# A change to a kernel

A Trainium2 kernel in raw Bass. Each change is traced through the code before it is run; then its result is given, and at the end why.

## The inputs

From the reference program:

~~~python
D_MODEL = 2048
BATCH = 1
SEQ = 256
DEPTH = 2
RET_HEADS = 4
RET_HEAD_DIM = D_MODEL // 8
RET_V_DIM = D_MODEL // 8
RET_W = RET_HEADS * RET_HEAD_DIM
RET_VW = RET_HEADS * RET_V_DIM
RET_CHUNK = 128
ROPE_BASE = 10000.0
LRU_W = D_MODEL // 2
LRU_BLOCKS = 8
LRU_BW = LRU_W // LRU_BLOCKS
LRU_CONV = 4
LRU_C = 8.0
MOBA_HEADS = 16
MOBA_HEAD_DIM = D_MODEL // MOBA_HEADS
MOBA_W = MOBA_HEADS * MOBA_HEAD_DIM
MOBA_BLOCK = 256
MOBA_TOPK = 3
MOBA_QCHUNK = 32
REL_BUCKETS = 32
REL_MAX_DIST = 128
D_FF = 11 * D_MODEL // 4
FFN_CONV = 3
EPS = 1e-6
EV_IN = 3 * RET_W + RET_VW + 2 * LRU_W
EV_CAT = RET_VW + LRU_W
OD_IN = 3 * MOBA_W
kernel_name = "hybrid_retention_rglru_moba_convffn"
_drawn_inputs = setup_inputs
def setup_inputs(seed: int = 0) -> dict:
    key = jax.random.key(seed)
    ks = jax.random.split(key, 24)
    ne = (DEPTH + 1) // 2
    no = DEPTH // 2
    f32 = jnp.float32
    def nrm(k, shape, fan):
        return jax.random.normal(k, shape, f32) * (fan ** -0.5)
    def gain(k, shape):
        return 1.0 + 0.02 * jax.random.normal(k, shape, f32)
    def small(k, shape):
        return 0.01 * jax.random.normal(k, shape, f32)
    u = jax.random.uniform(ks[11], (ne, LRU_W), f32, minval=0.9, maxval=0.999)
    p = u ** (1.0 / LRU_C)
    lam = jnp.log(p) - jnp.log1p(-p)
    return {
        "x": jax.random.normal(ks[0], (BATCH, SEQ, D_MODEL), f32),
        "norm_mix": gain(ks[1], (DEPTH, D_MODEL)),
        "norm_ffn": gain(ks[2], (DEPTH, D_MODEL)),
        "ev_w_in": nrm(ks[3], (ne, D_MODEL, EV_IN), D_MODEL),
        "ret_norm": gain(ks[4], (ne, RET_VW)),
        "lru_conv_w": nrm(ks[5], (ne, LRU_CONV, LRU_W), LRU_CONV),
        "lru_conv_b": small(ks[6], (ne, LRU_W)),
        "lru_w_a": nrm(ks[7], (ne, LRU_BLOCKS, LRU_BW, LRU_BW), LRU_BW),
        "lru_b_a": small(ks[8], (ne, LRU_W)),
        "lru_w_i": nrm(ks[9], (ne, LRU_BLOCKS, LRU_BW, LRU_BW), LRU_BW),
        "lru_b_i": small(ks[10], (ne, LRU_W)),
        "lru_lambda": lam,
        "ev_w_out": nrm(ks[12], (ne, EV_CAT, D_MODEL), EV_CAT),
        "od_w_in": nrm(ks[13], (no, D_MODEL, OD_IN), D_MODEL),
        "q_norm": gain(ks[14], (no, MOBA_HEAD_DIM)),
        "k_norm": gain(ks[15], (no, MOBA_HEAD_DIM)),
        "od_w_out": nrm(ks[16], (no, MOBA_W, D_MODEL), MOBA_W),
        "rel_bias": 0.1 * jax.random.normal(ks[17], (REL_BUCKETS, MOBA_HEADS), f32),
        "ffn_w_up": nrm(ks[18], (DEPTH, D_MODEL, 2 * D_FF), D_MODEL),
        "ffn_conv_w": nrm(ks[19], (DEPTH, FFN_CONV, 2 * D_FF), FFN_CONV),
        "ffn_conv_b": small(ks[20], (DEPTH, 2 * D_FF)),
        "ffn_w_down": nrm(ks[21], (DEPTH, D_FF, D_MODEL), D_FF),
    }
def setup_inputs(seed=0):
    import zlib
    import numpy as np
    out = dict(_drawn_inputs(seed))
    spreads = {}
    factors = {'norm_ffn': 2.71,
     'ret_norm': 6.013,
     'lru_conv_b': 2.689,
     'lru_b_a': 64.0,
     'lru_b_i': 54.247,
     'q_norm': 8.0,
     'k_norm': 8.0,
     'rel_bias': 26.333,
     'ffn_conv_b': 5.542}
    for name, (base, spread) in spreads.items():
        noise = np.random.default_rng([zlib.crc32(name.encode()), seed]).standard_normal(out[name].shape)
        drawn = base * np.exp(spread * noise) if base else spread * noise
        out[name] = __import__('jax').numpy.asarray(drawn.astype(out[name].dtype))
    for name, factor in factors.items():
        out[name] = (out[name] * factor).astype(out[name].dtype)
    return out
~~~

## The kernel

This version passes the check below. Parts that the changes do not touch are left out, as marked.

~~~python
import numpy as np
import concourse.bass as bass
from concourse import mybir
F32, F32R = mybir.dt.float32, mybir.dt.float32r
ALU, ACT, AX = mybir.AluOpType, mybir.ActivationFunctionType, mybir.AxisListType
P = 128
D = 2048
S = 256
KT = D // P
D_FF = 11 * D // 4
FT = D_FF // P
NB = 512
BT = NB // P
CT = 2
RING = 4
KC = KT // CT
FC = FT // CT
PAIRS = D_FF // NB
OUTB = D // NB
EPS = 1e-6
RET_HEADS, RET_DIM = 4, 256
LRU_TAPS, FFN_TAPS = 4, 3
HEADS, HEAD_DIM = 16, 128
REL_BUCKETS, REL_MAX_DIST = 32, 128
MASKED = -1e30
LOG1P_TERMS = 10
PARAM_FIELDS = [("gain", 4 * KT), ("ret_norm", 8), ("lru_conv_w", LRU_TAPS * 8), ("lru_conv_b", 8),
                ("lru_b_a", 8), ("lru_b_i", 8), ("lru_lambda", 8), ("q_norm", 1), ("k_norm", 1),
                ("ffn_conv_w", 2 * FFN_TAPS * 2 * FT), ("ffn_conv_b", 2 * 2 * FT)]
PARAM_AT = {}
N_PARAMS = 0
# ... lines 32 to 34 left out
EVEN_BLOCKS = [("xl", 0, 4096), ("xl", 1, 4608), ("gl", 0, 5120), ("gl", 1, 5632),
               ("q", 0, 0), ("k", 0, 1024), ("v", 0, 2048), ("g", 0, 3072),
               ("q", 1, 512), ("k", 1, 1536), ("v", 1, 2560), ("g", 1, 3584)]
ODD_BLOCKS = [(kind, i, at * D + i * NB) for i in range(4) for at, kind in enumerate("qkv")]
INB = len(EVEN_BLOCKS)
EVEN_GROUPS = [0, 1, 0, 1, 0, 0, 1, 0, 0, 1, 0, 0]
ODD_GROUPS = [0, 0, 1, 0, 0, 1, 0, 0, 1, 0, 0, 0]
LAYER_BLOCKS = INB + OUTB + 2 * PAIRS + OUTB
LAYER_TURNS = (INB * KC + OUTB * KC + 2 * PAIRS * KC + OUTB * FC) // RING
# ... lines 44 to 62 left out
    def __init__(self, eng, sem):
        self.eng, self.sem, self.base, self.n = eng, sem, 0, 0
    def __call__(self, instruction):
        self.n += 1
        instruction.then_inc(self.sem, 1)
    def sync(self):
        self.eng.wait_ge(self.sem, self.base + self.n)
def spread(ap, n):
    return bass.AP(ap.tensor, ap.offset, [ap.ap[0], [0, n], ap.ap[1]])
def build(nc, x_t, params, w_gates, rope, decay, rel_bias, buckets, identity,
# ... lines 73 to 77 left out
    def place(name, shape, dtype=F32, offset=None):
        size = int(np.prod(shape[1:])) * 4
        if offset is None:
            offset = at[0]
            at[0] += (size + 31) // 32 * 32
        return nc.alloc_sbuf_tensor_at(name, shape, dtype, offset=offset), offset
# ... lines 84 to 86 left out
    x_res, _ = place("x_res", [P, KT, S])
    xs, _ = place("xs", [P, KT, 2, S], F32R)
# ... lines 89 to 91 left out
    buf_g, _ = place("buf_g", [P, BT, S])
# ... lines 93 to 95 left out
    par, _ = place("par", [P, N_PARAMS])
# ... lines 97 to 104 left out
    def work(name, shape, offset=None):
        if offset is None:
            offset = ws[0]
            ws[0] += int(np.prod(shape[1:])) * 4
            assert ws[0] <= act_at + FT * 2 * S * 4, name
        return place(name, shape, F32, offset)
# ... lines 111 to 133 left out
    rel_ext, _ = place("rel_ext", [P, HEADS], F32, act_at)
    bucket_t, _ = place("bucket_t", [P, 3 * P], F32, act_at + 64)
    line, _ = place("line", [P, 3 * P], F32, act_at + 64 + 3 * P * 4)
    bias_line = nc.dram_tensor("bias_line", (HEADS, 3 * P), F32, kind="Internal").ap()
    ps = nc.alloc_psum_tensor("ps", [P, 8, NB], F32)
    def sem(name):
        return nc.alloc_semaphore(name)
    landed = [sem(f"landed{s}") for s in range(RING)]
    hi_ready, lo_ready, chunk_used = sem("hi_ready"), sem("lo_ready"), sem("chunk_used")
    cross_copied, acc_drained, normed = sem("cross_copied"), sem("acc_drained"), sem("normed")
    x_loaded = [sem(f"x_loaded{j}") for j in range(4)]
    const_loaded, work_loaded = sem("const_loaded"), sem("work_loaded")
    consts_set = sem("consts_set")
    xs_hi, xs_lo, squared, ss_added, ss_ready = (
        sem("xs_hi"), sem("xs_lo"), sem("squared"), sem("ss_added"), sem("ss_ready"))
    stat_summed, stat_read, stat_rsq, rstd_ready = sem("stat_summed"), sem("stat_read"), sem("stat_rsq"), sem("rstd_ready")
    dve_step, act_step = sem("dve_step"), sem("act_step")
    tap_first, conv_done, gelu_done = sem("tap_first"), sem("conv_done"), sem("gelu_done")
    prod_ready, act_hi, act_lo = sem("prod_ready"), sem("act_hi"), sem("act_lo")
    lam_abs, lam_exp, lru_c_ready = sem("lam_abs"), sem("lam_exp"), sem("lru_c_ready")
    line_done, line_copied, line_stored = sem("line_done"), sem("line_copied"), sem("line_stored")
# ... lines 155 to 168 left out
    stored = sem("stored")
    def param(name, k=0):
        c = PARAM_AT[name] + k
        return par[:, c:c + 1]
    def tiles(bank, n=4):
        return ps[:, bank:bank + (n + 1) // 2, :].rearrange("p b (u s) -> p (b u) s", s=S)[:, 0:n, :]
    def chunk_end(q, c):
        return RING * q + c + 1
    MIX_ORDER = ([4, 5, 6, 7, 0, 1, 2, 3], list(range(KC)))
# ... lines 178 to 180 left out
    def _(sp):
        def load(w, q, c, cols, rows):
            s = c % RING
            turn = q + c // RING
            if not (isinstance(turn, int) and turn == 0):
                sp.wait_ge(lo_ready, RING * (turn - 1) + s + 1)
            src = w[rows * CT * P:(rows + 1) * CT * P, cols].rearrange("(t p) n -> p t n", p=P)
            sp.dma_start(raw[:, s, :, :], src).then_inc(landed[s], 16)
        for ph in phases:
            l = ph.layer
            for b, (_, _, col) in enumerate(ODD_BLOCKS if l else EVEN_BLOCKS):
                for c in range(KC):
                    load(w_in[l], ph.q_in + 2 * b, c, slice(col, col + NB), c)
            for b in range(OUTB):
                for c in range(KC):
                    load(w_out[l], ph.q_out + 2 * b, c, slice(b * NB, (b + 1) * NB), MIX_ORDER[l][c])
            with sp.Fori(0, PAIRS) as j:
                for half in range(2):
                    for c in range(KC):
                        load(w_up[l], ph.q_up + 4 * j + 2 * half, c, bass.ds(j * NB + half * D_FF, NB), c)
            for b in range(OUTB):
                for c in range(FC):
                    load(w_down[l], ph.q_down, FC * b + c, slice(b * NB, (b + 1) * NB), c)
    @block.gpsimd
    def _(pool):
        nc.gpsimd.memset(ones[:, :], 1.0).then_inc(consts_set, 1)
        pool.wait_ge(consts_set, 1)
        nc.gpsimd.memset(rel_ext[REL_BUCKETS:REL_BUCKETS + 1, :], MASKED).then_inc(consts_set, 1)
        pool.wait_ge(line_copied, 1)
        pool.dma_start(bias_line[:, :], line[0:HEADS, :]).then_inc(line_stored, 16)
        pool.wait_ge(line_stored, 16)
        pool.wait_ge(chunk_used, RING * LAYER_TURNS)
        hankel = bass.AP(bias_line.tensor, 0, [[1, P], [3 * P, HEADS], [1, S]])
        pool.dma_start(bias[:, :, :], hankel).then_inc(bias_loaded, 16)
        for b in range(OUTB):
            pool.wait_ge(acc_drained, phases[1].n_down + b + 1)
            pool.dma_start(out_t[:, b * BT:(b + 1) * BT, :], x_res[:, b * BT:(b + 1) * BT, :]).then_inc(stored, 16)
        pool.wait_ge(stored, 16 * OUTB)
    @block.scalar
    def _(eng):
        act_f = nc.scalar.activation
        step = Steps(eng, act_step)
        for j in range(4):
            eng.dma_start(x_res[:, j * BT:(j + 1) * BT, :], x_t[:, j * BT:(j + 1) * BT, :]).then_inc(x_loaded[j], 16)
            if j == 0:
                eng.dma_start(par[:, :], params).then_inc(const_loaded, 16)
        eng.dma_start(rel_ext[0:REL_BUCKETS, :], rel_bias).then_inc(work_loaded, 16)
        eng.dma_start(bucket_t[0:REL_BUCKETS + 1, :], buckets).then_inc(work_loaded, 16)
        eng.dma_start(gates_w[:, :, :, :], w_gates).then_inc(work_loaded, 16)
        eng.dma_start(rope_t[:, :, :], rope).then_inc(work_loaded, 16)
        eng.dma_start(decay_t[:, :, :], decay).then_inc(work_loaded, 16)
        eng.dma_start(ident[:, :], identity).then_inc(work_loaded, 16)
        def split(q, c):
            s, turn = c % RING, q + c // RING
            eng.wait_ge(landed[s], 16 * (turn + 1))
            if not (isinstance(turn, int) and turn == 0):
                eng.wait_ge(chunk_used, RING * (turn - 1) + s + 1)
            act_f(w_hi[:, s, :, :], raw[:, s, :, :], ACT.Copy).then_inc(hi_ready, 1)
        def copy_cross(n, used, group):
            eng.wait_ge(chunk_used, used)
            if not (isinstance(n, int) and n == 0):
                eng.wait_ge(acc_drained, n)
            act_f(cross[:, :, :], ps[:, 4 * group:4 * group + 4, S:2 * S], ACT.Copy).then_inc(cross_copied, 1)
        def split_x(j, norm):
            for t in range(j * BT, (j + 1) * BT):
                ins = act_f(xs[:, t, 0, :], x_res[:, t, :], ACT.Copy, scale=param("gain", norm * KT + t))
            ins.then_inc(xs_hi, 1)
            if j or norm:
                eng.wait_ge(ss_added, 4 * norm + j)
            act_f(buf_g[:, :, :], x_res[:, j * BT:(j + 1) * BT, :], ACT.Square).then_inc(squared, 1)
        def residual(stage, j, n, used, group, norm):
            if stage == 2:
                copy_cross(n, used, group)
            if stage == 3 and norm is not None:
                eng.wait_ge(acc_drained, n + 1)
                split_x(j, norm)
        def stats(norm):
            eng.wait_ge(stat_read, norm + 1)
            act_f(stat_y, stat_v, ACT.Abs_reciprocal_sqrt).then_inc(stat_rsq, 1)
        def mlp_post(stage, ph, half, j):
            n, k = ph.n_up + 2 * j + half, ph.layer * 2 * PAIRS + 2 * j + half
# ... lines 262 to 271 left out
            if stage == 6 and half == 0:
                eng.wait_ge(conv_done, k + 1)
                act_f(buf_g[:, :, :], buf_g[:, :, :], ACT.Gelu_apprx_tanh).then_inc(gelu_done, 1)
            if stage == 7 and half == 1:
                g = ph.layer * PAIRS + j
                eng.wait_ge(prod_ready, g + 1)
                act_f(act[:, bass.ds(j * BT, BT), 0, :], buf_v[:, :, :], ACT.Copy).then_inc(act_hi, 1)
        def conv_at(layer, tap, half, j, t):
            base = PARAM_AT["ffn_conv_w"] + (layer * FFN_TAPS + tap) * 2 * FT + half * FT + t
            return par[:, bass.ds(base + j * BT, 1)]
        def conv_b_at(layer, half, j, t):
            base = PARAM_AT["ffn_conv_b"] + layer * 2 * FT + half * FT + t
            return par[:, bass.ds(base + j * BT, 1)]
        def lru_conv_first(half):
            eng.wait_ge(normed, half + 1)
            for t in range(BT):
                k = half * BT + t
                ins = act_f(xc[:, k, :], h[:, t, :], ACT.Identity, scale=param("lru_conv_w", (LRU_TAPS - 1) * 8 + k),
                            bias=param("lru_conv_b", k))
            ins.then_inc(xc_first, 1)
# ... lines 292 to 307 left out
        def lru_root(half):
            eng.wait_ge(lru_tanh, half + 1)
            act_f(buf_g[:, :, :], lru_t[:, :, :], ACT.Sqrt, scale=-1.0).then_inc(lru_sqrt, 1)
        def mix_split(k, first_tile, src):
            eng.wait_ge(mix_prod, k + 1)
            if k == 0:
                eng.wait_ge(line_stored, 16)
            act_f(act[:, first_tile:first_tile + BT, 0, :], src, ACT.Copy).then_inc(mix_hi, 1)
        def gelu_branch(half):
            eng.wait_ge(normed, 3 + half)
            act_f(gl_gelu[:, half * BT:(half + 1) * BT, :], h[:, :, :], ACT.Gelu_apprx_tanh).then_inc(gelu_gl, 1)
        def silu_gate(grp):
            eng.wait_ge(normed, (7, 10)[grp])
            act_f(ret_gate[:, :, :], h[:, :, :], ACT.Silu).then_inc(gate_silu, 1)
        def ret_square(grp):
            eng.wait_ge(ret_out, grp + 1)
            act_f(ret_sq[:, :, :], tiles(6), ACT.Square).then_inc(ret_squared, 1)
        def ret_rsqrt(grp):
            eng.wait_ge(ret_stat_read, grp + 1)
            act_f(buf_g[:, 0:2, :], buf_g[:, 2:4, :], ACT.Abs_reciprocal_sqrt).then_inc(ret_rsq, 1)
        def qk_square(i, is_k):
            src = ak if is_k else aq
            eng.wait_ge(normed, phases[1].normed_in + 2 * i + is_k + 1)
            act_f(att_sq[:, :, :], src[:, i % 2, :, :], ACT.Square).then_inc(qk_squared, 1)
        def qk_rsqrt(i, is_k):
            eng.wait_ge(qk_stat_read, 2 * i + is_k + 1)
            act_f(buf_g[:, :, :], buf_v[:, :, :], ACT.Abs_reciprocal_sqrt).then_inc(qk_rsq, 1)
        def exps(i):
            eng.wait_ge(negmax_ready, i + 1)
            for b in range(BT):
                for r, part in enumerate((slice(0, P), slice(P, 3 * P))):
                    k = 2 * b + r
                    ins = act_f(probs[:, b, part], probs[:, b, part], ACT.Exp, bias=small[:, 1, k:k + 1],
                                accum_out=small[:, 2, k:k + 1])
            ins.then_inc(exp_done, 1)
        def copy_turned(i):
            eng.wait_ge(turned, i + 1)
            act_f(probs_t[:, :, :], ps[:, 4:8, 0:3 * P], ACT.Copy).then_inc(turned_copied, 1)
        def att_split(i):
            eng.wait_ge(pv_done, i + 1)
            act_f(act[:, i * BT:(i + 1) * BT, 0, :], tiles(4), ACT.Copy).then_inc(mix_hi, 1)
        def even_post(b, stage):
            ph = phases[0]
# ... lines 351 to 359 left out
                half = (4, 7).index(b)
                mix_split(half, 8 + half * BT, buf_v[:, :, :])
            if b in (3, 4) and stage == 3:
                gelu_branch(b - 3)
            if b in (8, 12) and stage == 3:
                silu_gate((8, 12).index(b))
            if (b, stage) in ((8, 4), (12, 1)):
                ret_square((8, 12).index(b))
            if (b, stage) in ((8, 7), (12, 4)):
                ret_rsqrt((8, 12).index(b))
            if (b, stage) in ((9, 2), (12, 5)):
                grp = (9, 12).index(b)
                mix_split(2 + grp, grp * BT, ret_o[:, :, :])
        def odd_post(b, stage):
            ph = phases[1]
            if stage == 2 and b and ODD_BLOCKS[b - 1][0] != "v":
                copy_cross(ph.n_in + b - 1, RING * (ph.q_in + 2 * b), ODD_GROUPS[b - 1])
            i, kind = b // 3, b % 3
            if b in (4, 7, 10) and stage == 3:
                copy_turned(i - 1)
            if kind in (1, 2):
                if stage == 3:
                    qk_square(i, kind - 1)
                if stage == 5:
                    qk_rsqrt(i, kind - 1)
            if (b, stage) in ((3, 5), (6, 5), (9, 5), (12, 2)):
                exps(i - 1)
            if (b, stage) == (12, 3):
                copy_turned(3)
            if (b, stage) in ((4, 7), (7, 7), (11, 4), (12, 4)):
                att_split((4, 7, 11, 12).index(b))
        eng.wait_ge(const_loaded, 16)
        for ph in phases:
            l = ph.layer
            post = odd_post if l else even_post
            for b in range(INB):
                for c in range(KC):
                    if (l, b, c % 2) == (0, 0, 0):
                        eng.wait_ge(x_loaded[c // 2], 16)
                        split_x(c // 2, 0)
                    split(ph.q_in + 2 * b, c)
                    if b == 0 and l:
                        residual(c, 3, phases[0].n_down + 3, RING * ph.q_in, 1, 2)
                    if (l, b, c) == (0, 0, 5):
                        eng.wait_ge(line_done, 1)
                        act_f(line[0:HEADS, :], ps[0:HEADS, 5, 0:3 * P], ACT.Copy).then_inc(line_copied, 1)
                    if (l, b, c) == (0, 1, 7):
                        eng.wait_ge(lam_abs, 1)
                        act_f(small[:, 1, :], small[:, 0, :], ACT.Exp, scale=-1.0).then_inc(lam_exp, 1)
                    post(b, c)
                    if b == 0 and c == 7:
# ... lines 411 to 442 left out
    def _(pe):
        mm = nc.tensor.matmul
        def chunk_products(q, c, src, kt, group, first, last):
            s, turn = c % RING, q + c // RING
            pe.wait_ge(lo_ready, RING * turn + s + 1)
            for u in range(CT):
                for m in range(BT):
                    bank, cols = 4 * group + m, slice(m * P, (m + 1) * P)
                    rhs = src[:, kt + u, :, :].rearrange("p a s -> p (a s)")
                    mm(ps[:, bank, :], w_hi[:, s, u, cols], rhs, start=first and u == 0, stop=False)
                    ins = mm(ps[:, bank, 0:S], w_lo[:, s, u, cols], rhs[:, 0:S], start=False, stop=last and u == CT - 1)
            ins.then_inc(chunk_used, 1)
        def chunk_values(q, c, group, first, last):
            s, turn = c % RING, q + c // RING
            pe.wait_ge(lo_ready, RING * turn + s + 1)
            for u in range(CT):
                for t in range(2):
                    x_hi, x_lo = (xs[:, CT * (c % KC) + u, a, t * P:(t + 1) * P] for a in range(2))
                    out = ps[:, 4 * group + t, :]
                    mm(out, x_hi, w_hi[:, s, u, :], start=first and u == 0, stop=False)
                    mm(out, x_hi, w_lo[:, s, u, :], start=False, stop=False)
                    ins = mm(out, x_lo, w_hi[:, s, u, :], start=False, stop=last and u == CT - 1)
            ins.then_inc(chunk_used, 1)
        def stats(norm):
            pe.wait_ge(ss_ready, norm + 1)
            mm(ps[:, 4, 0:S], ones[:, :], sumsq[:, :], start=True, stop=True)
            for t in range(2):
                ins = mm(ps[:, 4, S + t:S + t + 1], sumsq[:, t * P:(t + 1) * P], ones[:, 0:1], start=True, stop=True)
            ins.then_inc(stat_summed, 1)
        def lru_gate_products(half):
            pe.wait_ge(xc_ready, half + 1)
            pe.wait_ge(acc_drained, (2, 4)[half])
            for g in range(2):
                for t in range(BT):
                    ins = mm(tiles(4 + 2 * g)[:, t, :], gates_w[:, g, half * BT + t, :], xc[:, half * BT + t, :],
                             start=True, stop=True)
            ins.then_inc(gates_done, 1)
        def ret_scores(grp):
            pe.wait_ge(rot_ready, 2 * grp + 2)
            pe.wait_ge(acc_drained, (7, 10)[grp])
            for a in range(2):
                for keys, queries, to in ((slice(0, P), slice(0, S), slice(0, S)),
                                          (slice(P, S), slice(P, S), slice(S, S + P))):
                    for e in range(2):
                        ins = mm(ps[:, 4 + a, to], rk[:, 2 * a + e, keys], rq[:, 2 * a + e, queries],
                                 start=e == 0, stop=e == 1)
            ins.then_inc(ret_scored, 1)
        def weighted_values(out, values, cols, weights):
            mm(out, values[:, 0, cols], weights[:, 0:S], start=True, stop=False, skip_group_check=True)
            return mm(out[:, P:S], values[:, 1, cols], weights[:, S:S + P], start=False, stop=True, skip_group_check=True)
        def ret_values(grp):
            pe.wait_ge(ret_s_ready, grp + 1)
            pe.wait_ge(acc_drained, (6, 10)[grp] + 1)
            for a in range(2):
                for e in range(2):
                    cols = slice((2 * a + e) * P, (2 * a + e + 1) * P)
                    ins = weighted_values(tiles(6)[:, 2 * a + e, :], rv, cols, ret_s[:, a, :])
            ins.then_inc(ret_out, 1)
        def ret_sums(grp):
            pe.wait_ge(ret_squared, grp + 1)
            for a in range(2):
                for e in range(2):
                    ins = mm(ps[:, 4, a * S:(a + 1) * S], ones[:, :], ret_sq[:, 2 * a + e, :], start=e == 0, stop=e == 1)
            ins.then_inc(ret_summed, 1)
        def even_extra(b, c):
# ... lines 508 to 510 left out
                pe.wait_ge(gates_read, b // 3)
            if (b, c) in ((7, 3), (11, 0)):
                ret_scores((7, 11).index(b))
            if (b, c) == (9, 0):
                pe.wait_ge(ret_copied, 1)
                pe.wait_ge(ret_stat_read, 1)
            if b in (8, 12) and c == 0:
                ret_values((8, 12).index(b))
            if (b, c) in ((8, 6), (12, 3)):
                ret_sums((8, 12).index(b))
        def qk_sums(i, is_k):
            pe.wait_ge(qk_squared, 2 * i + is_k + 1)
            if i:
                pe.wait_ge(turned_copied, i)
            flat = att_sq[:, :, :].rearrange("p t s -> p (t s)")
            for u in range(2):
                ins = mm(ps[:, 6 + u, :], ones[:, :], flat[:, u * NB:(u + 1) * NB], start=True, stop=True)
            ins.then_inc(qk_summed, 1)
# ... lines 529 to 539 left out
        def turn(i):
            pe.wait_ge(probs_ready, i + 1)
            for b in range(BT):
                for r in range(3):
                    part = slice(r * P, (r + 1) * P)
                    ins = nc.tensor.transpose(ps[:, 4 + b, part], probs[:, b, part], ident[:, :])
            ins.then_inc(turned, 1)
        def att_values(i):
            pe.wait_ge(turned_copied, i + 1)
            pe.wait_ge(acc_drained, phases[1].n_in + 3 * i + 3)
            for b in range(BT):
                cols = slice(b * P, (b + 1) * P)
                ins = weighted_values(tiles(4)[:, b, :], av[:, i % 2], cols, probs_t[:, b, :])
            ins.then_inc(pv_done, 1)
# ... lines 554 to 561 left out
            if (b, c) in ((4, 6), (7, 6), (11, 0), (12, 4)):
                att_values((4, 7, 11, 12).index(b))
            if (b, c) in ((5, 0), (8, 0)):
                pe.wait_ge(mix_lo, 4 + i)
        def bias_line_product():
            pe.wait_ge(consts_set, 2)
            pe.wait_ge(work_loaded, 16 * 6)
            mm(ps[0:HEADS, 5, 0:3 * P], rel_ext[0:REL_BUCKETS + 1, :], bucket_t[0:REL_BUCKETS + 1, :],
               start=True, stop=True).then_inc(line_done, 1)
        for ph in phases:
            l = ph.layer
            extra = odd_extra if l else even_extra
            blocks, groups = (ODD_BLOCKS, ODD_GROUPS) if l else (EVEN_BLOCKS, EVEN_GROUPS)
            for b in range(INB):
                for c in range(KC):
                    extra(b, c)
                    if b == 0 and c % 2 == 0:
                        pe.wait_ge(xs_lo, 4 * (2 * l) + c // 2 + 1)
                    if b == 0 and c == 6:
                        pe.wait_ge(xs_lo, 4 * (2 * l) + 4)
                        stats(2 * l)
                    if (l, b, c) == (0, 0, 5):
                        bias_line_product()
                    group = groups[b]
                    if c == 0 and (b or l):
                        same = [k for k in range(b) if groups[k] == group]
                        pe.wait_ge(acc_drained, ph.n_in + (same[-1] + 1 if same else group - 1) if same or l else 1)
                    if b == 1 and c == 0:
                        pe.wait_ge(rstd_ready, 2 * l + 1)
                    if blocks[b][0] == "v":
                        chunk_values(ph.q_in + 2 * b, c, group, c == 0, c == KC - 1)
                    else:
                        chunk_products(ph.q_in + 2 * b, c, xs, CT * c, group, c == 0, c == KC - 1)
            for b in range(OUTB):
                for c in range(KC):
# ... lines 597 to 604 left out
                        if l == 0:
                            pe.wait_ge(ret_stat_read, 2)
                    chunk_products(ph.q_out + 2 * b, c, act, kt, b % 2, c == 0, c == KC - 1)
            for half in range(2):
                for c in range(KC):
                    if half == 0 and c % 2 == 0:
                        pe.wait_ge(xs_lo, 4 * (2 * l + 1) + c // 2 + 1)
                    if c == 0:
                        pe.wait_ge(acc_drained, ph.n_up + half - 1)
                    if half == 0 and c == 6:
                        pe.wait_ge(acc_drained, ph.n_up)
                        stats(2 * l + 1)
                    if half == 1 and c == 0:
                        pe.wait_ge(rstd_ready, 2 * l + 2)
                    chunk_products(ph.q_up + 2 * half, c, xs, CT * c, half, c == 0, c == KC - 1)
            with pe.Fori(1, PAIRS) as j:
                for half in range(2):
                    pe.wait_ge(acc_drained, ph.n_up + 2 * j + half - 1)
                    for c in range(KC):
                        chunk_products(ph.q_up + 4 * j + 2 * half, c, xs, CT * c, half, c == 0, c == KC - 1)
# ... lines 625 to 631 left out
    def _(eng):
        v = nc.vector
        stt, tt, ts = v.scalar_tensor_tensor, v.tensor_tensor, v.tensor_scalar
        step = Steps(eng, dve_step)
        def split(q, c):
            s, turn = c % RING, q + c // RING
            eng.wait_ge(hi_ready, RING * turn + s + 1)
            tt(w_lo[:, s, :, :], raw[:, s, :, :], w_hi[:, s, :, :].bitcast(F32), ALU.subtract).then_inc(lo_ready, 1)
        def drain_normed(n, n_cross, n_normed, group, dst):
            eng.wait_ge(cross_copied, n_cross)
            step.sync()
            tt(dst, ps[:, 4 * group:4 * group + 4, 0:S], cross[:, :, :], ALU.add).then_inc(acc_drained, 1)
            eng.wait_ge(acc_drained, n + 1)
            tt(dst, dst, spread(rstd[:, 0:S], BT), ALU.mult).then_inc(normed, 1)
            eng.wait_ge(normed, n_normed)
        def drain_values(n, used, group, dst):
            eng.wait_ge(chunk_used, used)
            step.sync()
            step(ts(dst[:, 0, :], ps[:, 4 * group, :], rstd[:, S:S + 1], None, ALU.mult))
            ts(dst[:, 1, :], ps[:, 4 * group + 1, :], rstd[:, S + 1:S + 2], None, ALU.mult).then_inc(acc_drained, 1)
            eng.wait_ge(acc_drained, n + 1)
        def add_residual(j, n, n_cross, group):
            eng.wait_ge(cross_copied, n_cross)
            x = x_res[:, j * BT:(j + 1) * BT, :]
            step.sync()
            step(tt(x, x, cross[:, :, :], ALU.add))
            step.sync()
            tt(x, x, ps[:, 4 * group:4 * group + 4, 0:S], ALU.add).then_inc(acc_drained, 1)
            eng.wait_ge(acc_drained, n + 1)
        def split_x(j, norm):
            eng.wait_ge(xs_hi, 4 * norm + j + 1)
            for t in range(j * BT, (j + 1) * BT):
                ins = stt(out=xs[:, t, 1, :], in0=x_res[:, t, :], scalar=param("gain", norm * KT + t),
                          in1=xs[:, t, 0, :].bitcast(F32), op0=ALU.mult, op1=ALU.subtract)
            ins.then_inc(xs_lo, 1)
        def sum_squares(j, norm):
            eng.wait_ge(squared, 4 * norm + j + 1)
            if j == 0 and norm:
                eng.wait_ge(rstd_ready, norm)
            step.sync()
            dst = sumsq[:, :] if j == 0 else stat_sum
            v.tensor_reduce(dst, buf_g[:, :, :].rearrange("p t s -> p s t"), AX.X, ALU.add).then_inc(ss_added, 1)
            eng.wait_ge(ss_added, 4 * norm + j + 1)
            if j:
                ins = tt(sumsq[:, :], sumsq[:, :], stat_sum, ALU.add)
                if j == 3:
                    ins.then_inc(ss_ready, 1)
                    eng.wait_ge(ss_ready, norm + 1)
                else:
                    step(ins)
        def residual(stage, j, n, n_cross, group, norm):
            if stage == 2:
                add_residual(j, n, n_cross, group)
            if stage == 4 and norm is not None:
                split_x(j, norm)
            if stage == 5 and norm is not None:
                sum_squares(j, norm)
        def newton(y, x, t):
            step.sync()
            step(stt(out=t, in0=y, scalar=-0.5, in1=y, op0=ALU.mult, op1=ALU.mult))
            step.sync()
            step(tt(t, t, x, ALU.mult))
            step.sync()
        def stats(norm):
            eng.wait_ge(stat_summed, norm + 1)
            step.sync()
            ts(stat_v, ps[:, 4, 0:S + 2], 1.0 / D, EPS, ALU.mult, ALU.add).then_inc(stat_read, 1)
            eng.wait_ge(stat_read, norm + 1)
            eng.wait_ge(stat_rsq, norm + 1)
            newton(stat_y, stat_v, rstd[:, :])
            stt(out=rstd[:, :], in0=rstd[:, :], scalar=1.5, in1=stat_y, op0=ALU.add, op1=ALU.mult).then_inc(rstd_ready, 1)
            eng.wait_ge(rstd_ready, norm + 1)
# ... lines 704 to 734 left out
        def conv_at(layer, tap, half, j, t):
            base = PARAM_AT["ffn_conv_w"] + (layer * FFN_TAPS + tap) * 2 * FT + half * FT + t
            return par[:, bass.ds(base + j * BT, 1)]
        def lru_constant():
            lam = par[:, PARAM_AT["lru_lambda"]:PARAM_AT["lru_lambda"] + 8]
            a, y, s, z = (small[:, k, :] for k in range(4))
            step(ts(z, lam, -1.0, None, ALU.mult))
            step.sync()
            tt(a, lam, z, ALU.max).then_inc(lam_abs, 1)
            eng.wait_ge(lam_exp, 1)
            step(ts(s, y, 2.0, None, ALU.add))
            step.sync()
            step(v.reciprocal(a, s))
            step.sync()
            step(tt(s, a, y, ALU.mult))
            step.sync()
            step(tt(y, s, s, ALU.mult))
            step.sync()
            step(ts(a, y, 2.0 / (2 * LOG1P_TERMS - 1), 2.0 / (2 * LOG1P_TERMS - 3), ALU.mult, ALU.add))
            for k in range(LOG1P_TERMS - 3, -1, -1):
                step.sync()
                step(tt(a, a, y, ALU.mult))
                step.sync()
                step(ts(a, a, 2.0 / (2 * k + 1), None, ALU.add))
            step.sync()
            step(tt(a, a, s, ALU.mult))
            step(ts(z, z, 0.0, None, ALU.max))
            step.sync()
            step(tt(a, a, z, ALU.add))
            step.sync()
            ts(lru_c[:, :], a, -4.0, None, ALU.mult).then_inc(lru_c_ready, 1)
# ... lines 766 to 813 left out
        def mix_split(k, first_tile, src):
            eng.wait_ge(mix_hi, k + 1)
            part = act[:, first_tile:first_tile + BT, :, :]
            tt(part[:, :, 1, :], src, part[:, :, 0, :].bitcast(F32), ALU.subtract).then_inc(mix_lo, 1)
            eng.wait_ge(mix_lo, k + 1)
        def rotate(stage, k, dst):
            if stage == 5:
                if k == 0:
                    eng.wait_ge(work_loaded, 16 * 6)
                step(tt(rot_a[:, :, :], h[:, :, :], spread(rope_t[:, 0, :], BT), ALU.mult))
                step(tt(rot_b[:, :, :], h[:, :, :], spread(rope_t[:, 1, :], BT), ALU.mult))
            if stage == 7:
                a, b, d = (m[:, :, :].rearrange("p (h u) s -> p h u s", u=2) for m in (rot_a, rot_b, dst))
                step.sync()
                step(tt(d[:, :, 0, :], a[:, :, 0, :], b[:, :, 1, :], ALU.subtract))
                tt(d[:, :, 1, :], b[:, :, 0, :], a[:, :, 1, :], ALU.add).then_inc(rot_ready, 1)
                eng.wait_ge(rot_ready, k + 1)
        def ret_decay(grp):
            eng.wait_ge(ret_scored, grp + 1)
            step.sync()
            for a in range(2):
                d = decay_t[:, 2 * grp + a, :]
                step(tt(ret_s[:, a, 0:S], ps[:, 4 + a, 0:S], d, ALU.mult))
                ins = tt(ret_s[:, a, S:S + P], ps[:, 4 + a, S:S + P], d[:, 0:P], ALU.mult)
                if a == 0:
                    step(ins)
            ins.then_inc(ret_s_ready, 1)
        def ret_copy(grp):
            eng.wait_ge(ret_squared, grp + 1)
            step.sync()
            v.tensor_copy(ret_o[:, :, :], tiles(6)).then_inc(ret_copied, 1)
        def ret_norm(stage, grp):
            y, x, t = buf_g[:, 0:2, :], buf_g[:, 2:4, :], buf_v[:, 0:2, :]
            if stage == 0:
                eng.wait_ge(ret_summed, grp + 1)
                eng.wait_ge(ret_copied, grp + 1)
                step.sync()
                ts(x, tiles(4, 2), 1.0 / RET_DIM, EPS, ALU.mult, ALU.add).then_inc(ret_stat_read, 1)
                eng.wait_ge(ret_stat_read, grp + 1)
            elif stage == 1:
                eng.wait_ge(ret_rsq, grp + 1)
                newton(y, x, t)
                step(stt(out=y, in0=t, scalar=1.5, in1=y, op0=ALU.add, op1=ALU.mult))
            elif stage == 2:
                step.sync()
                for k in range(BT):
                    step(stt(out=ret_o[:, k, :], in0=ret_o[:, k, :], scalar=param("ret_norm", grp * BT + k),
                             in1=y[:, k // 2, :], op0=ALU.mult, op1=ALU.mult))
                eng.wait_ge(gate_silu, grp + 1)
                step.sync()
                tt(ret_o[:, :, :], ret_o[:, :, :], ret_gate[:, :, :], ALU.mult).then_inc(mix_prod, 1)
            else:
                mix_split(2 + grp, grp * BT, ret_o[:, :, :])
        def even_post(b, stage):
            ph = phases[0]
# ... lines 869 to 879 left out
                lru_decay(stage, (3, 6).index(b)) if stage >= 4 else None
            if b in (4, 7):
                lru_scan(stage, (4, 7).index(b))
            if b in (5, 6, 9, 10) and stage in (5, 7):
                k = (5, 6, 9, 10).index(b)
                rotate(stage, k, rk if k % 2 else rq)
            if (b, stage) in ((7, 7), (11, 5)):
                ret_decay((7, 11).index(b))
            if (b, stage) in ((8, 4), (12, 1)):
                ret_copy((8, 12).index(b))
            if (b, stage) in ((8, 7), (12, 4)):
                ret_norm(0, (8, 12).index(b))
            if (b, stage) in ((9, 0), (12, 4)):
                ret_norm(1, (9, 12).index(b))
            if (b, stage) in ((9, 1), (12, 4)):
                ret_norm(2, (9, 12).index(b))
            if (b, stage) in ((9, 3), (12, 5)):
                ret_norm(3, (9, 12).index(b))
        def h_free(b):
            last = EVEN_BLOCKS[b - 2][0] if b >= 2 else None
            if b == 1:
                return
            if last == "xl":
                eng.wait_ge(xc_first, (2, 3).index(b) + 1)
            if last == "gl":
                eng.wait_ge(gelu_gl, (4, 5).index(b) + 1)
            if last == "g":
                eng.wait_ge(gate_silu, 1)
# ... lines 908 to 953 left out
        def odd_post(b, stage):
            ph = phases[1]
            if stage == 2 and b:
                kind, i, _ = ODD_BLOCKS[b - 1]
                if kind == "v":
                    drain_values(ph.n_in + b - 1, RING * (ph.q_in + 2 * b), ODD_GROUPS[b - 1], av[:, i % 2])
                else:
                    k = 2 * i + (kind == "k") + 1
                    drain_normed(ph.n_in + b - 1, ph.cross_in + k, ph.normed_in + k, ODD_GROUPS[b - 1],
                                 (ak if kind == "k" else aq)[:, i % 2, :, :])
            i, kind = b // 3, b % 3
            if kind in (1, 2) and stage in (4, 6, 7):
                qk_norm((4, 6, 7).index(stage), i, kind - 1)
            if (b, stage) in ((3, 4), (6, 4), (9, 4), (12, 2)):
                logits(i - 1)
            if (b, stage) in ((3, 6), (6, 6), (9, 6), (12, 3)):
                normalise(i - 1)
            if (b, stage) in ((4, 7), (7, 7), (11, 7), (12, 5)):
                k = (4, 7, 11, 12).index(b)
                eng.wait_ge(mix_hi, 4 + k + 1)
                part = act[:, k * BT:(k + 1) * BT, :, :]
                tt(part[:, :, 1, :], tiles(4), part[:, :, 0, :].bitcast(F32), ALU.subtract).then_inc(mix_lo, 1)
        eng.wait_ge(const_loaded, 16)
        for ph in phases:
            l = ph.layer
            post = odd_post if l else even_post
            for b in range(INB):
                for c in range(KC):
                    if (l, b, c % 2) == (0, 0, 0):
                        split_x(c // 2, 0)
                    split(ph.q_in + 2 * b, c)
                    if (l, b, c % 2) == (0, 0, 0):
                        sum_squares(c // 2, 0)
                    if (l, b, c) == (0, 1, 7):
                        lru_constant()
                    if b == 0 and l:
                        residual(c, 3, phases[0].n_down + 3, ph.cross_in, 1, 2)
                    post(b, c)
                    if b == 0 and c == 7:
# ... lines 993 to 1029 left out
    half = RET_DIM // 2
# ... lines 1031 to 1042 left out
    buckets = (np.arange(REL_BUCKETS + 1)[:, None] == bucket[None, :]).astype(np.float32)
    return rope, decay.transpose(1, 0, 2).astype(np.float32), buckets, np.eye(P, dtype=np.float32)
def kernel(**inputs):
# ... lines 1046 to 1048 left out
    def by_tile(v):
        return v.reshape(-1, P).T
    gain = np.concatenate([a["norm_mix"][0], a["norm_ffn"][0], a["norm_mix"][1], a["norm_ffn"][1]])
    fields = dict(gain=gain, **{k: a[k] for k, _ in PARAM_FIELDS if k != "gain"})
    rope, decay, buckets, identity = tables()
    arrays = {
        "x_t": a["x"][0].T.reshape(KT, P, S).transpose(1, 0, 2),
        "params": np.concatenate([by_tile(fields[k]) for k, _ in PARAM_FIELDS], axis=1),
# ... lines 1057 to 1065 left out
    aps = [nc.dram_tensor(k, v.shape, mybir.dt.from_np(v.dtype), kind="ExternalInput").ap() for k, v in arrays.items()]
    out = nc.dram_tensor("out_t", (P, KT, S), F32, kind="ExternalOutput").ap()
# ... lines 1068 to 1072 left out
~~~

## The check

Each version is built for the chip and then run in the instruction-level simulator with its race detector on. The run must end, and the outputs must be finite and agree with the reference within bounds. A version can fail by a data race, a semaphore race, a deadlock, NaN or inf, wrong values, a read of memory that it has not written, or a refusal by the build. The simulator fills memory that was never written with NaN and refuses most reads of bytes that still belong to an earlier tile.

## Change 1, to the kernel above

~~~diff
--- before.py
+++ after.py
@@ -142,10 +142,10 @@
     hi_ready, lo_ready, chunk_used = sem("hi_ready"), sem("lo_ready"), sem("chunk_used")
     cross_copied, acc_drained, normed = sem("cross_copied"), sem("acc_drained"), sem("normed")
     x_loaded = [sem(f"x_loaded{j}") for j in range(4)]
-    const_loaded, work_loaded = sem("const_loaded"), sem("work_loaded")
+    const_loaded, bias_tables_loaded, work_loaded = sem("const_loaded"), sem("bias_tables_loaded"), sem("work_loaded")
     consts_set = sem("consts_set")
-    xs_hi, xs_lo, squared, ss_added, ss_ready = (
-        sem("xs_hi"), sem("xs_lo"), sem("squared"), sem("ss_added"), sem("ss_ready"))
+    first_hi, first_lo, xs_hi, xs_lo = sem("first_hi"), sem("first_lo"), sem("xs_hi"), sem("xs_lo")
+    squared, ss_added, ss_ready = sem("squared"), sem("ss_added"), sem("ss_ready")
     stat_summed, stat_read, stat_rsq, rstd_ready = sem("stat_summed"), sem("stat_read"), sem("stat_rsq"), sem("rstd_ready")
     dve_step, act_step = sem("dve_step"), sem("act_step")
     tap_first, conv_done, gelu_done = sem("tap_first"), sem("conv_done"), sem("gelu_done")
@@ -220,12 +220,12 @@
     def _(eng):
         act_f = nc.scalar.activation
         step = Steps(eng, act_step)
+        eng.dma_start(par[:, :], params).then_inc(const_loaded, 16)
         for j in range(4):
+            if j == 2:
+                eng.dma_start(rel_ext[0:REL_BUCKETS, :], rel_bias).then_inc(bias_tables_loaded, 16)
+                eng.dma_start(bucket_t[0:REL_BUCKETS + 1, :], buckets).then_inc(bias_tables_loaded, 16)
             eng.dma_start(x_res[:, j * BT:(j + 1) * BT, :], x_t[:, j * BT:(j + 1) * BT, :]).then_inc(x_loaded[j], 16)
-            if j == 0:
-                eng.dma_start(par[:, :], params).then_inc(const_loaded, 16)
-        eng.dma_start(rel_ext[0:REL_BUCKETS, :], rel_bias).then_inc(work_loaded, 16)
-        eng.dma_start(bucket_t[0:REL_BUCKETS + 1, :], buckets).then_inc(work_loaded, 16)
         eng.dma_start(gates_w[:, :, :, :], w_gates).then_inc(work_loaded, 16)
         eng.dma_start(rope_t[:, :, :], rope).then_inc(work_loaded, 16)
         eng.dma_start(decay_t[:, :, :], decay).then_inc(work_loaded, 16)
@@ -245,9 +245,17 @@
             for t in range(j * BT, (j + 1) * BT):
                 ins = act_f(xs[:, t, 0, :], x_res[:, t, :], ACT.Copy, scale=param("gain", norm * KT + t))
             ins.then_inc(xs_hi, 1)
-            if j or norm:
-                eng.wait_ge(ss_added, 4 * norm + j)
+            eng.wait_ge(ss_added, 4 * norm + j)
             act_f(buf_g[:, :, :], x_res[:, j * BT:(j + 1) * BT, :], ACT.Square).then_inc(squared, 1)
+        def split_x_pair(c):
+            for t in range(CT * c, CT * (c + 1)):
+                ins = act_f(xs[:, t, 0, :], x_res[:, t, :], ACT.Copy, scale=param("gain", t))
+            ins.then_inc(first_hi, 1)
+            if c % 2:
+                j = c // 2
+                if j:
+                    eng.wait_ge(ss_added, j)
+                act_f(buf_g[:, :, :], x_res[:, j * BT:(j + 1) * BT, :], ACT.Square).then_inc(squared, 1)
         def residual(stage, j, n, used, group, norm):
             if stage == 2:
                 copy_cross(n, used, group)
@@ -363,11 +371,11 @@
                 gelu_branch(b - 3)
             if b in (8, 12) and stage == 3:
                 silu_gate((8, 12).index(b))
-            if (b, stage) in ((8, 4), (12, 1)):
-                ret_square((8, 12).index(b))
-            if (b, stage) in ((8, 7), (12, 4)):
+            if (b, stage) in ((8, 4), (11, 5)):
+                ret_square((8, 11).index(b))
+            if (b, stage) in ((8, 7), (12, 1)):
                 ret_rsqrt((8, 12).index(b))
-            if (b, stage) in ((9, 2), (12, 5)):
+            if (b, stage) in ((9, 2), (12, 4)):
                 grp = (9, 12).index(b)
                 mix_split(2 + grp, grp * BT, ret_o[:, :, :])
         def odd_post(b, stage):
@@ -388,16 +396,18 @@
                 copy_turned(3)
             if (b, stage) in ((4, 7), (7, 7), (11, 4), (12, 4)):
                 att_split((4, 7, 11, 12).index(b))
-        eng.wait_ge(const_loaded, 16)
         for ph in phases:
             l = ph.layer
             post = odd_post if l else even_post
             for b in range(INB):
                 for c in range(KC):
-                    if (l, b, c % 2) == (0, 0, 0):
-                        eng.wait_ge(x_loaded[c // 2], 16)
-                        split_x(c // 2, 0)
                     split(ph.q_in + 2 * b, c)
+                    if (l, b) == (0, 0):
+                        if c == 0:
+                            eng.wait_ge(const_loaded, 16)
+                        if c % 2 == 0:
+                            eng.wait_ge(x_loaded[c // 2], 16)
+                        split_x_pair(c)
                     if b == 0 and l:
                         residual(c, 3, phases[0].n_down + 3, RING * ph.q_in, 1, 2)
                     if (l, b, c) == (0, 0, 5):
@@ -514,10 +524,10 @@
             if (b, c) == (9, 0):
                 pe.wait_ge(ret_copied, 1)
                 pe.wait_ge(ret_stat_read, 1)
-            if b in (8, 12) and c == 0:
-                ret_values((8, 12).index(b))
-            if (b, c) in ((8, 6), (12, 3)):
-                ret_sums((8, 12).index(b))
+            if (b, c) in ((8, 0), (11, 4)):
+                ret_values((8, 11).index(b))
+            if (b, c) in ((8, 6), (11, 7)):
+                ret_sums((8, 11).index(b))
         def qk_sums(i, is_k):
             pe.wait_ge(qk_squared, 2 * i + is_k + 1)
             if i:
@@ -565,7 +575,7 @@
                 pe.wait_ge(mix_lo, 4 + i)
         def bias_line_product():
             pe.wait_ge(consts_set, 2)
-            pe.wait_ge(work_loaded, 16 * 6)
+            pe.wait_ge(bias_tables_loaded, 16 * 2)
             mm(ps[0:HEADS, 5, 0:3 * P], rel_ext[0:REL_BUCKETS + 1, :], bucket_t[0:REL_BUCKETS + 1, :],
                start=True, stop=True).then_inc(line_done, 1)
         for ph in phases:
@@ -575,19 +585,20 @@
             for b in range(INB):
                 for c in range(KC):
                     extra(b, c)
-                    if b == 0 and c % 2 == 0:
-                        pe.wait_ge(xs_lo, 4 * (2 * l) + c // 2 + 1)
-                    if b == 0 and c == 6:
-                        pe.wait_ge(xs_lo, 4 * (2 * l) + 4)
+                    if b == 0 and l == 0:
+                        pe.wait_ge(first_lo, c + 1)
+                    if b == 0 and l and c % 2 == 0:
+                        pe.wait_ge(xs_lo, 4 * (2 * l - 1) + c // 2 + 1)
+                    if b == 0 and c == 7:
                         stats(2 * l)
-                    if (l, b, c) == (0, 0, 5):
+                    if (l, b, c) == (0, 0, 2):
                         bias_line_product()
                     group = groups[b]
                     if c == 0 and (b or l):
                         same = [k for k in range(b) if groups[k] == group]
                         pe.wait_ge(acc_drained, ph.n_in + (same[-1] + 1 if same else group - 1) if same or l else 1)
                     if b == 1 and c == 0:
-                        pe.wait_ge(rstd_ready, 2 * l + 1)
+                        pe.wait_ge(stat_read, 2 * l + 1)
                     if blocks[b][0] == "v":
                         chunk_values(ph.q_in + 2 * b, c, group, c == 0, c == KC - 1)
                     else:
@@ -608,14 +619,14 @@
             for half in range(2):
                 for c in range(KC):
                     if half == 0 and c % 2 == 0:
-                        pe.wait_ge(xs_lo, 4 * (2 * l + 1) + c // 2 + 1)
+                        pe.wait_ge(xs_lo, 4 * (2 * l) + c // 2 + 1)
                     if c == 0:
                         pe.wait_ge(acc_drained, ph.n_up + half - 1)
-                    if half == 0 and c == 6:
+                    if half == 0 and c == 7:
                         pe.wait_ge(acc_drained, ph.n_up)
                         stats(2 * l + 1)
                     if half == 1 and c == 0:
-                        pe.wait_ge(rstd_ready, 2 * l + 2)
+                        pe.wait_ge(stat_read, 2 * l + 2)
                     chunk_products(ph.q_up + 2 * half, c, xs, CT * c, half, c == 0, c == KC - 1)
             with pe.Fori(1, PAIRS) as j:
                 for half in range(2):
@@ -659,11 +670,17 @@
             tt(x, x, ps[:, 4 * group:4 * group + 4, 0:S], ALU.add).then_inc(acc_drained, 1)
             eng.wait_ge(acc_drained, n + 1)
         def split_x(j, norm):
-            eng.wait_ge(xs_hi, 4 * norm + j + 1)
+            eng.wait_ge(xs_hi, 4 * (norm - 1) + j + 1)
             for t in range(j * BT, (j + 1) * BT):
                 ins = stt(out=xs[:, t, 1, :], in0=x_res[:, t, :], scalar=param("gain", norm * KT + t),
                           in1=xs[:, t, 0, :].bitcast(F32), op0=ALU.mult, op1=ALU.subtract)
             ins.then_inc(xs_lo, 1)
+        def split_x_pair(c):
+            eng.wait_ge(first_hi, c + 1)
+            for t in range(CT * c, CT * (c + 1)):
+                ins = stt(out=xs[:, t, 1, :], in0=x_res[:, t, :], scalar=param("gain", t),
+                          in1=xs[:, t, 0, :].bitcast(F32), op0=ALU.mult, op1=ALU.subtract)
+            ins.then_inc(first_lo, 1)
         def sum_squares(j, norm):
             eng.wait_ge(squared, 4 * norm + j + 1)
             if j == 0 and norm:
@@ -819,7 +836,7 @@
         def rotate(stage, k, dst):
             if stage == 5:
                 if k == 0:
-                    eng.wait_ge(work_loaded, 16 * 6)
+                    eng.wait_ge(work_loaded, 16 * 4)
                 step(tt(rot_a[:, :, :], h[:, :, :], spread(rope_t[:, 0, :], BT), ALU.mult))
                 step(tt(rot_b[:, :, :], h[:, :, :], spread(rope_t[:, 1, :], BT), ALU.mult))
             if stage == 7:
@@ -859,6 +876,7 @@
                 for k in range(BT):
                     step(stt(out=ret_o[:, k, :], in0=ret_o[:, k, :], scalar=param("ret_norm", grp * BT + k),
                              in1=y[:, k // 2, :], op0=ALU.mult, op1=ALU.mult))
+            elif stage == 3:
                 eng.wait_ge(gate_silu, grp + 1)
                 step.sync()
                 tt(ret_o[:, :, :], ret_o[:, :, :], ret_gate[:, :, :], ALU.mult).then_inc(mix_prod, 1)
@@ -883,18 +901,20 @@
             if b in (5, 6, 9, 10) and stage in (5, 7):
                 k = (5, 6, 9, 10).index(b)
                 rotate(stage, k, rk if k % 2 else rq)
-            if (b, stage) in ((7, 7), (11, 5)):
+            if (b, stage) in ((7, 7), (11, 3)):
                 ret_decay((7, 11).index(b))
-            if (b, stage) in ((8, 4), (12, 1)):
-                ret_copy((8, 12).index(b))
-            if (b, stage) in ((8, 7), (12, 4)):
+            if (b, stage) in ((8, 4), (11, 6)):
+                ret_copy((8, 11).index(b))
+            if (b, stage) in ((8, 7), (12, 0)):
                 ret_norm(0, (8, 12).index(b))
-            if (b, stage) in ((9, 0), (12, 4)):
+            if (b, stage) in ((9, 0), (12, 1)):
                 ret_norm(1, (9, 12).index(b))
-            if (b, stage) in ((9, 1), (12, 4)):
+            if (b, stage) in ((9, 1), (12, 1)):
                 ret_norm(2, (9, 12).index(b))
+            if (b, stage) in ((9, 1), (12, 3)):
+                ret_norm(3, (9, 12).index(b))
             if (b, stage) in ((9, 3), (12, 5)):
-                ret_norm(3, (9, 12).index(b))
+                ret_norm(4, (9, 12).index(b))
         def h_free(b):
             last = EVEN_BLOCKS[b - 2][0] if b >= 2 else None
             if b == 1:
@@ -979,11 +999,11 @@
             post = odd_post if l else even_post
             for b in range(INB):
                 for c in range(KC):
-                    if (l, b, c % 2) == (0, 0, 0):
-                        split_x(c // 2, 0)
                     split(ph.q_in + 2 * b, c)
-                    if (l, b, c % 2) == (0, 0, 0):
-                        sum_squares(c // 2, 0)
+                    if (l, b) == (0, 0):
+                        split_x_pair(c)
+                        if c % 2:
+                            sum_squares(c // 2, 0)
                     if (l, b, c) == (0, 1, 7):
                         lru_constant()
                     if b == 0 and l:
~~~

### Trace

1. Hunks in order.
 - Semaphores: adds `bias_tables_loaded`, `first_hi`, `first_lo`.
 - Scalar DMAs: `params` goes first. `rel_ext` and `bucket_t` loads move before x part 2 and count on `bias_tables_loaded`. `work_loaded` keeps gates, rope, decay and identity.
 - Scalar `split_x` drops its guard; new `split_x_pair(c)` counts on `first_hi`.
 - Scalar retention group 1: square (12,1)→(11,5), rsqrt (12,4)→(12,1), mix split (12,5)→(12,4).
 - Scalar main loop: weight split first, then the const and x waits, then the pair.
 - PE: values 12,0→11,4; sums 12,3→11,7 (banks 4, 6, 7).
 - PE `bias_line_product`: wait changes to `bias_tables_loaded` 32; call moves c=5→c=2 (bank 5).
 - PE main: `first_lo` waits, rebased `xs_lo`, `stats` at c=7, `stat_read` in place of `rstd_ready`.
 - Vector: rebased `xs_hi`, new pair split, `work_loaded` 96→64 in `rotate`, retention stages moved, and `ret_norm` split into five stages.

2. Does the `xs_hi`/`xs_lo` rebasing hold? Norm 0 now counts on `first_*`. Norm 1 gives 1..4, norm 2 gives 5..8, norm 3 gives 9..12. PE at l=1, b=0 waits `4 * (2 * l - 1) + c // 2 + 1` = 5..8. The up projection waits `4 * (2 * l) + ...`, which is 1..4 and 9..12. Vector waits `4 * (norm - 1) + j + 1`. All agree.

3. Are the first tiles ordered? Pair c writes tiles 2c and 2c+1. Scalar waits x part c//2 at even c, and part j holds tiles 4j..4j+3, so odd c is covered. `const_loaded` 16 is waited at c=0 before `param`. Vector waits `first_hi` c+1, whose producer followed both waits. PE waits `first_lo` c+1 before reading tiles 2c and 2c+1. The last trip is c=7: tiles 14 and 15, count 8.

4. Is `buf_g` safe across pairs? Square j runs at c=2j+1 after `ss_added` ≥ j. Vector `sum_squares(j)` waits `squared` j+1. For later norms `4 * norm + j` still counts four from norm 0. The dropped guard changes nothing for norm ≥ 1.

5. Does `stats` at c=7 block? PE needs `ss_ready` 1. Vector reaches `sum_squares(3)` after weight split 7, which needs `chunk_used` 4 through Scalar. PE has issued chunks 0..6 by then, so no cycle appears. The Vector and Scalar `stats` calls sit in left-out lines under `if b == 0 and c == 7:`, presumably unchanged.

6. Is `stat_read` enough for block 1? Block 1 writes banks 4..7. `stat_read` is incremented by the Vector instruction that reads bank 4, so that read is finished. `rstd` is a Vector buffer that PE never reads. Bank 5 is read by Scalar's line copy at (0,0,5). PE at b=1 waits `acc_drained` 1, whose Vector producer waits `cross_copied` 1, and that Scalar instruction comes after the line copy in a strict FIFO (the Trainium skill, PSUM page). Bank 5 is released by that chain.

7. Is the bias product fed at c=2? `rel_ext` rows 0..31 and `bucket_t` rows 0..32 are the only two DMAs on `bias_tables_loaded`; 32 is the complete total. Row 32 of `rel_ext` comes from the Pool memset, waited by `consts_set` 2. Both writers precede the read.

8. What else did the old PE wait cover? The old line was `pe.wait_ge(work_loaded, 16 * 6)` at l=0, b=0. It also covered `gates_w`, `rope_t`, `decay_t` and `ident` for every later PE instruction. The new wait is on another semaphore, so each PE reader needs checking.
 - `ident`: `turn(i)` waits `probs_ready`, which Vector produces in layer 1, long after its own `work_loaded` 64. Ordered.
 - `rope_t` and `decay_t`: Vector reads them at (5,5) and (7,7) onward, after `rotate` with k=0 waits 64. Ordered.
 - `gates_w`: taken in the next step.

9. Who orders `gates_w` before `lru_gate_products`? It reads `gates_w[:, g, half * BT + t, :]` after `pe.wait_ge(xc_ready, half + 1)` and `pe.wait_ge(acc_drained, (2, 4)[half])`. For half 0, `acc_drained` 2 is the drain of block 1. Its consumer side is `lru_decay` at (3, ≥4) and `gates_read` with `b // 3`, so the product of half 0 belongs around blocks 2 and 3. Vector's only printed wait on `work_loaded` is at (5,5), which is later. Scalar issues the DMA but never waits on it; `xc_first` waits `normed`, and its operands are `h` and `par`. `bias_tables_loaded` counts earlier DMAs only, and the Trainium skill's DMA page says neither queue nor engine orders completion. `landed` belongs to the weight stream. No printed chain reaches the `gates_w` write.

10. Could an unseen line close it? Parts of `even_extra`, `lru_conv` and `lru_gates` are left out. The diff changes none of them. A hidden wait on `work_loaded` for the old total of 96 could never be met now, since four DMAs give 64. The printed lines show no closing wait, so the read stays unordered.

11. Retention move, remaining places. `ret_scores(1)` at (11,0) waits `acc_drained` 10; blocks 10 and 11 use group 0, so banks 4..7 are free. Vector decays at (11,3). PE values at (11,4) wait `ret_s_ready` 2 and `acc_drained` 11, the drain of block 10 (`v`) at (11,2). Scalar squares at (11,5); Vector copies at (11,6) after `ret_squared` 2; PE sums at (11,7) write bank 4, whose readers finished before `ret_s_ready`. The copy reads banks 6 and 7, so no bank is shared.

12. Block 12: Vector norm 0 at stage 0, Scalar rsqrt at 1, Vector norms 1 and 2 at 1. Block 11 drains at stage 2, Scalar gates at 3, and Vector multiplies at 3 after `gate_silu` 2. Scalar splits at 4 and Vector at 5. Each wait's producer comes earlier in its engine's program. For group 0, stages 2 and 3 both run at (9,1) in the old order.

13. Weighing. The forecast finding is the removed cover of step 8: PE reads `gates_w` with nothing ordering it after the DMA write. Timing may well deliver the bytes first, but the race detector asks for an order, which is missing on every schedule. No hang or count mismatch was found in front of it. The expected first failure is a data race on `gates_w`; the remaining doubt lies in the left-out lines.

Verdict before the run: it fails with a data race (chance of passing: 7 in 100).

### Result

The version failed with a data race.

~~~text
RaceCondition: Single-core race (core 0)
READ(gates_w_78) without proper synchronization with prior op WRITE(gates_w_78) that updates work_loaded to 16, but this READ only waited on work_loaded >= 0. The prior op is SDMA packets on HWDGE queue of Activation (qActDynamicHW) engines 0,1,2,3,4,5,6,7,8,9,10,11,12,13,14,15 (#7 on engine 0).
Prior Instruction I-1287 : ACT DMACopy out=[dt.float32@gates_w_78_set:[[2048, 128], [1, 2048]]] in=[dt.float32@w_gates_set:[[2048, 128], [1, 2048]]] queue=qActDynamicHW mode=Copy oob_is_err=True cce_op=AluOpType.bypass single_packet=False ant_dge_precooked=True  update:S[work_loaded]+=16
Current Instruction I-3974 :  PE Matmult wait:S[acc_drained]>=2 out=[dt.float32@ps_set+2048:[[4096, 128], [1, 256]]] in=[dt.float32@xc_66_set:[[2048, 128], [1, 256]], dt.float32@gates_w_78_set:[[2048, 128], [1, 128]]] start_tensor_calc=True stop_tensor_calc=True tile_size=(128, 128) tile_position=(0, 0) 
~~~

## Trying a fix

Steps 8 and 9 found this fault: the `gates_w` write that brings `work_loaded` to 16, and the PE matmul carrying `acc_drained` >= 2, which has waited on `work_loaded` >= 0. A repair must put the full count of the four remaining DMAs, 64, before that read, in `lru_gate_products` itself.

~~~diff
--- before.py
+++ after.py
@@ -481,4 +481,5 @@
             ins.then_inc(stat_summed, 1)
         def lru_gate_products(half):
+            pe.wait_ge(work_loaded, 16 * 4)
             pe.wait_ge(xc_ready, half + 1)
             pe.wait_ge(acc_drained, (2, 4)[half])
~~~

The wait stands in PE program order before every read of `gates_w`, and also before the later reads of `ident`. Gates, rope, decay and identity give exactly 4 * 16 = 64, so no partial count is trusted. Scalar issues all four DMAs before its main loop without waiting for PE, so no cycle arises. No space changes. The remaining risk is a second fault in the moved retention stages or the `stat_read` waits, where left-out lines matter; the printed chains hold. Chance of passing: 89 in 100.

The patched version passed the check.

The run confirms that the read of `gates_w` was the only fault the check met; the patched version was not run on a chip. The patch cures it and keeps the whole change. Half 1 repeats a wait that half 0 has already met, and half 0 also waits for `rope_t`, `decay_t` and `ident`, since a count below 64 does not prove that any given one of the four loads has landed. The wait need not stand in `lru_gate_products` itself, as the try says it must: any place in the PE program ahead of the first gate product orders the read, though one ahead of the bias product would give back part of the change. The printed code shows no second place to mend.

## Why change 1 failed

The rule comes from the Trainium skill's DMA page: a DMA's semaphore shows that its data has landed only at its full count, and the queue or engine is no substitute for waiting on it. Before the change, the PE wait for 96 in `bias_line_product` at (0,0,5) stood ahead of the gate products in program order and so protected them.

A chip has the same gap: no printed wait orders the landing before the matmul, and neither the queue nor the engine does so, so the matmul can read whatever those bytes held before if the load is late. How often that occurs is not run.

The trace in hindsight. The forecast was right. Step 8 decided it by asking what else the old 96 wait covered, and step 9 found the unordered `gates_w` read; both hold.

One sentence of step 6 is too wide. Block 1 writes banks 4..7 only in layer 0, for `ODD_GROUPS[1]` is 0 and in layer 1 it writes banks 0..3. The step's conclusion stands, because those banks are guarded by `acc_drained` and are not the ones `stats` writes.

Step 6 rests on the left-out call of `drain_normed` for block 0, step 5 on the left-out `stats` calls, and step 9 guesses the call site of the gate products. Step 10's doubt about an unseen wait is settled by "only waited on work_loaded >= 0". The trace named no second fault, and the patched version passed without showing one.

To carry over. When a change narrows an engine's wait on a shared load semaphore to fewer DMAs, list every buffer the old total covered. Then find, for each later reader on that engine, and on any engine that was ordered only through it, a wait or a chain of waits that still puts the read after the load.
